# A change to a kernel

A Trainium2 kernel in raw Bass. Each change is traced through the code before it is run; then its result is given, and at the end why.

## The inputs

From the reference program:

~~~python
D_MODEL = 1024
BATCH = 1
SEQ = 512
DEPTH = 4
CHUNK = 64
N_META = 16
N_MIXERS = 4
EPS = 1e-6
NEG_INF = -1e30
ROPE_BASE = 10000.0
Q_BLOCK = 128
MLA_HEADS = 8
MLA_NOPE = 128
MLA_ROPE = 64
MLA_V = 128
MLA_QK = MLA_NOPE + MLA_ROPE
MLA_Q_LORA = 384
MLA_KV_LORA = 256
HGRN_EXPAND = 128
HGRN_HEADS = D_MODEL // HGRN_EXPAND
HGRN_DK = HGRN_EXPAND
HGRN_DV = D_MODEL // HGRN_HEADS
HGRN_CHUNK = 16
S5_GROUP = 16
S5_GROUPS = D_MODEL // S5_GROUP
S5_STATE = 64
S5_DT_MIN = 1e-3
S5_DT_MAX = 1e-1
RET_HEADS = 4
RET_DK = D_MODEL // RET_HEADS
RET_DV = 2 * RET_DK
FFN_HIDDEN = 2816
CONV_WIDTH = 3
N_MLA_L = (DEPTH + 3) // 4
N_HGRN_L = (DEPTH + 2) // 4
N_S5_L = (DEPTH + 1) // 4
N_RET_L = DEPTH // 4
kernel_name = "chunk_causal_hybrid_trunk"
F32 = jnp.float32
~~~

The reference program's inputs, by name, type and shape:

~~~text
x: float32 [1, 512, 1024]
meta_tokens: float32 [16, 1024]
norm_mix_g: float32 [4, 1024]
norm_ffn_g: float32 [4, 1024]
mla_w_down: float32 [1, 1024, 704]
mla_cq_norm_g: float32 [1, 384]
mla_ckv_norm_g: float32 [1, 256]
mla_w_uq: float32 [1, 384, 1536]
mla_w_ukv: float32 [1, 256, 2048]
mla_q_head_g: float32 [1, 192]
mla_k_head_g: float32 [1, 192]
mla_w_o: float32 [1, 1024, 1024]
hgrn_w_in: float32 [1, 1024, 4096]
hgrn_lb_logits: float32 [4, 1024]
hgrn_o_norm_g: float32 [1, 128]
hgrn_w_o: float32 [1, 1024, 1024]
s5_lam_re: float32 [1, 64, 64]
s5_lam_im: float32 [1, 64, 64]
s5_log_dt: float32 [1, 64]
s5_b_re: float32 [1, 64, 64, 16]
s5_b_im: float32 [1, 64, 64, 16]
s5_c_re: float32 [1, 64, 16, 64]
s5_c_im: float32 [1, 64, 16, 64]
s5_d: float32 [1, 1024]
s5_w_glu: float32 [1, 1024, 2048]
ret_w_in: float32 [1, 1024, 6144]
ret_gn_g: float32 [1, 2048]
ret_w_o: float32 [1, 2048, 1024]
ffn_w_up: float32 [4, 1024, 5632]
ffn_conv_w: float32 [4, 3, 5632]
ffn_conv_b: float32 [4, 5632]
ffn_w_down: float32 [4, 2816, 1024]
~~~

## The kernel

This version passes the check below. Parts that the changes do not touch are left out, as marked.

~~~python
from contextlib import ExitStack
import concourse.bass as bass
from concourse import mybir
F32 = mybir.dt.float32
F32R = mybir.dt.float32r
ALU = mybir.AluOpType
ACT = mybir.ActivationFunctionType
AX = mybir.AxisListType
P = 128
D = 1024
DT = D // P
SEQ, META = 512, 16
T = SEQ + META
HALF = T // 2
# ... lines 15 to 21 left out
QUARTER = T // 4
# ... lines 23 to 25 left out
LAST = "root"
HEADS = 8
NOPE, ROPE, VDIM = 128, 64, 128
QK = NOPE + ROPE
QL, KVL = 384, 256
FFN = 2816
KT = FFN // P
DOWN = (8, 7, 7)
RH, RDK, RDV = 4, 256, 512
S5P = 64
SUBLAYERS = ["mla", "ffn0", "hgrn", "ffn1", "s5", "ffn2", "ret", "ffn3"]
MLA_TILES = 6 + 2 + 7 + 22 * 7 + 15 + DT
HGRN_TILES = 16 * HEADS + DT
S5_TILES = 2 * DT
RET_TILES = 12 + 3 * (24 + DT) + 12 + DT
LAST_TILES = {"ffn": 1 + 2 * KT, "mla": 1 + MLA_TILES - DT, "hgrn": 1 + HGRN_TILES - DT, "s5": S5_TILES - DT, "ret": 1 + RET_TILES - DT}
CONSTS = 48
class Order:
    def __init__(self, sem, names, start=0):
        self.sem, self.names, self.start = sem, list(names), start
        self.index = {n: k for k, n in enumerate(self.names)}
        assert len(self.index) == len(self.names)
        self.at = 0
    def one(self, name):
        assert self.names[self.at] == name, (self.names[self.at], name)
        self.at = (self.at + 1) % len(self.names)
        return 1
    def step(self, name):
        self.one(name)
        return self.sem
    def done(self, name, round_=0):
        return round_ * len(self.names) + (self.start + self.index[name] + 1)
def plan(stages):
    units = {"mla": 30, "hgrn": 40, "s5": 2 * DT, "ret": 16 * RH, "ffn": 2 * KT + 3 * DT}
    tiles = {"mla": MLA_TILES, "hgrn": HGRN_TILES, "s5": S5_TILES, "ret": RET_TILES, "ffn": 2 * KT + DT}
# ... lines 61 to 67 left out
def trunk(nc, a, stages):
    at, n_units = plan(stages)
    n_units += 4 * DEBUG
    first = SUBLAYERS.index(stages[0])
    layer0 = min(int(s[3]) for s in stages if s[:3] == "ffn") if any(s[:3] == "ffn" for s in stages) else 0
    ctx = ExitStack()
    with ctx:
        def sem(name):
            return ctx.enter_context(nc.semaphore(name))
        place = [nc.sbuf_base + (-nc.sbuf_base) % 32]
        def sb(name, shape, dt=F32, at=None):
# ... lines 79 to 82 left out
            if at is None:
# ... lines 84 to 99 left out
        ident = sb("ident", [P, P])
# ... lines 101 to 107 left out
        assert place[0] <= nc.sbuf_usable_end, place[0]
# ... lines 109 to 113 left out
        tile_free = sem("tile_free")
# ... lines 115 to 118 left out
        norm_pe_done = Order(sem("norm_pe"), ["sums", "spread"])
# ... lines 120 to 130 left out
        def tile(g):
            return ps[:, g % 4, :, 0:HALF]
        def flat(g):
            return ps[:, g % 4].rearrange("p a b -> p (a b)")
        def halves(x):
            return x.rearrange("p (a b) -> p a b", a=2)
# ... lines 137 to 156 left out
        def project(pe, out, slot, b0, x, start, stop, inc=None, before={}):
            n = len(x)
            for k in range(n):
                if k in before:
                    pe.wait_ge(*before[k])
                for p, (w, v) in enumerate(((0, 0), (0, 1), (1, 0))):
                    for q in range(2):
                        mm = pe.matmul(out[:, q], wr[:, slot, w, b0 + k], x[k][v][:, q * HALF:(q + 1) * HALF],
                                       start=start and k == 0 and p == 0, stop=stop and k == n - 1 and p == 2)
            if inc is not None:
                mm.then_inc(inc, 1)
        def split_tiles(t, ks):
            return [(t[:, k, 0], t[:, k, 1]) for k in ks]
        def sums_pe(pe, g, col, srcs):
            for j, (src, rows) in enumerate(srcs):
                for q in range(4):
                    mm = pe.matmul(flat(g)[32 * q:32 * q + 32, col:col + QUARTER], ones[0:rows, 0:32],
                                   src[0:rows, q * QUARTER:(q + 1) * QUARTER],
                                   start=j == 0, stop=j == len(srcs) - 1, tile_position=(0, 32 * q))
            return mm
# ... lines 177 to 185 left out
            def one(name, ins, wait=True):
                ins.then_inc(o.sem, o.one((pre, name)))
                if wait:
                    dve.wait_ge(o.sem, o.done((pre, name), r))
# ... lines 190 to 207 left out
        def norm_sum_pe(pe, n, g):
# ... lines 209 to 212 left out
            sums_pe(pe, g, SUMS, [(sqsum[:], P)]).then_inc(norm_pe_done.sem, norm_pe_done.one("sums"))
        def norm_spread_pe(pe, n, g):
            pe.wait_ge(norm_dve_done.sem, norm_dve_done.done(("n", LAST), n))
            spread_pe(pe, g, rstd[:, 0:QUARTER]).then_inc(norm_pe_done.sem, norm_pe_done.one("spread"))
# ... lines 217 to 223 left out
        def norm_dve(dve, n, g, scratch=ub[:, 1, 2:]):
            dve.wait_ge(norm_pe_done.sem, norm_pe_done.done("sums", n))
# ... lines 226 to 228 left out
            dve.tensor_copy(halves(rstd[:]), tile(g)).then_inc(tile_free, 1)
# ... lines 230 to 264 left out
        def out_dve(dve, n, u0, g0):
            for m in range(DT):
                dve.wait_ge(unit_done, u0 + m + 1)
                dve.tensor_tensor(halves(h[:, m]), tile(g0 + m), halves(h[:, m]), ALU.add).then_inc(tile_free, 1)
# ... lines 269 to 280 left out
        def ffn_pe(pe, n, layer, u0, g0):
            x = split_tiles(xs, range(DT))
            ug, gg = u0, g0 + 1
            def up(s, i):
                pe.wait_ge(lo_ready, ug + s + 1 + i * 4)
                pe.wait_ge(tile_free, gg + s - 3 + i * 4)
                project(pe, tile(gg + s), (ug + s) % RING, 0, x, True, True, unit_done)
            first_tiles_pe(pe, n, u0, g0)
            for s in range(2, 4):
                up(s, 0)
            with pe.Fori(1, KT // 2) as i:
                for s in range(4):
                    up(s, i)
# ... lines 294 to 297 left out
            with pe.Fori(0, DT // 4) as i:
                for m in range(4):
                    pe.wait_ge(tile_free, gg + m - 3 + i * 4)
                    k0 = 0
                    for j, nb in enumerate(DOWN):
                        u = ug + 3 * m + j
                        pe.wait_ge(lo_ready, u + 1 + i * 12)
                        project(pe, tile(gg + m), u % RING, 0, split_tiles(hid, range(k0, k0 + nb)),
                                j == 0, j == 2, unit_done, {k - k0: w for k, w in late.items()})
                        k0 += nb
        def ffn_dve(dve, n, layer, u0, g0, last):
# ... lines 309 to 313 left out
            with dve.Fori(0, KT // 2) as i:
                for j in range(2):
                    for s in range(2):
# ... lines 317 to 319 left out
                        dve.tensor_tensor(halves(ub[:, s, 2:]), tile(gg + q), halves(rstd[:]), ALU.mult)\
# ... lines 321 to 340 left out
            def down(m, i):
# ... lines 342 to 347 left out
            if setup:
                for m in range(DT):
                    down(m, 0)
                    setup[3](dve, m)
            else:
                with dve.Fori(0, DT // 4) as i:
                    for m in range(4):
                        down(m, i)
# ... lines 356 to 405 left out
        def mla(n, u0, g0):
# ... lines 407 to 410 left out
            qn, qr, kn, kr = (parity(k) for k in range(4))
            vt = [work[:, 10 * j + 4:10 * j + 6].rearrange("p a b -> p (a b)") for j in range(2)]
            krot, sqkr, tab, misc = (work[:, k] for k in (6, 7, 8, 9))
            par, stat = misc[:, 0:16], misc[:, 16:96]
            sqn, sqr, rg, rt, vfm = (work[:, k] for k in range(20, 25))
            sqk = work[:, 17]
            fac = work[:, 16]
            scratch = work[:, 18:20].rearrange("p a b -> p (a b)")
            roots = work2[:, 10 * T:10 * T + 2 * QUARTER]
            prob = [work[:, 26 + k] for k in range(2)]
            pt = [scr[:, 2 * k:2 * k + 2].rearrange("p a b -> p (a b)") for k in range(2)]
            lat = [work[:, 20 + k] for k in range(6)]
# ... lines 423 to 441 stand in the diff
                          [("norm", t) for t in (0, 1, 3)] + ["gain", "up", "down", "turned"])
# ... lines 443 to 453 stand in the diff
            a_act = Order(sem("mla_a_act"), [({"S": "exp", "T": "copy", "O": "hi"}[k], b) for k, b in A_SEQ
                                             if (k, b) != ("T", QB)])
            a_pe = Order(sem("mla_a_pe"), A_SEQ)
            def rows(b):
                return P if b < QB else META
            def keys(b):
# ... lines 460 to 483 stand in the diff
                    pe.wait_ge(lo_ready, u0 + t + 1)
                    pe.wait_ge(tile_free, g0 + 1 + t - 3)
                    project(pe, tile(g0 + 1 + t), (u0 + t) % RING, 0, split_tiles(xs, range(DT)), True, True, unit_done)
                for k, (a0, a1, _) in enumerate(groups):
                    g = g0 + 7 + k
                    pe.wait_ge(tile_free, g - 3)
                    pe.wait_ge(l_act.sem, l_act.done(("square", a1 - 1)))
                    sums_pe(pe, g, SUMS, [(lsq[t], P) for t in range(a0, a1)]).then_inc(l_pe.sem, l_pe.one(f"sum{k}"))
                for k in range(2):
                    pe.wait_ge(l_dve.sem, l_dve.done((k, LAST)))
                    spread_pe(pe, g0 + 7 + k, lroots[k]).then_inc(l_pe.sem, l_pe.one(f"spread{k}"))
# ... lines 495 to 501 stand in the diff
                        project(pe, tile(g), u % RING, 0, cq, True, True, p_pe.step(s))
                    elif s == "qr":
                        project(pe, tile(g), u % RING, 3, cq, True, True, unit_done)
                    elif s == "kn":
                        pe.wait_ge(lo_ready, u + 2 + i * 4)
# ... lines 507 to 518 stand in the diff
                        k = int(s == "spreadk")
                        pe.wait_ge(p_dve.sem, p_dve.done(("f", LAST), h0) + i * 2 * len(p_dve.names))
                        spread_pe(pe, g, roots[:, k * QUARTER:(k + 1) * QUARTER]).then_inc(p_pe.sem, p_pe.one(s))
                def attend(s, j, h0, i, g):
                    k, b = s
                    pe.wait_ge(tile_free, g - 3 + i * W2)
                    R, K = rows(b), keys(b)
                    q0 = META + b * P if b < QB else 0
                    if k == "S":
                        pe.wait_ge(p_dve.sem, p_dve.done("kr", h0) + i * 2 * len(p_dve.names))
                        for c0, c1 in ((0, min(K, 512)), (512, K)):
                            if c0 < c1:
                                pe.matmul(flat(g)[0:R, c0:c1], qn[j][:, q0:q0 + R], kn[j][:, c0:c1], start=True, stop=False)
                                mm = pe.matmul(flat(g)[0:R, c0:c1], qr[j][0:ROPE, q0:q0 + R], kr[j][0:ROPE, c0:c1],
                                               start=False, stop=True)
                    elif k == "T":
                        pe.wait_ge(a_dve.sem, a_dve.done(("prob", b), h0) + i * 2 * len(a_dve.names))
                        for t in range(b + 1 if b < QB else 0):
                            pe.transpose(flat(g)[:, t * P:t * P + R], prob[b % 2][0:R, META + t * P:META + (t + 1) * P],
                                         ident[0:R, 0:R])
                        if b < QB:
                            mm = pe.transpose(flat(g)[0:META, 512:512 + R], prob[b % 2][0:R, 0:META], ident[0:R, 0:R])
                        else:
# ... lines 542 to 548 stand in the diff
                                      start=t == 0, stop=False)
                        mm = pe.matmul(flat(g)[:, 0:R], vt[j][0:META, 512:512 + P], pt[b % 2][0:META, 512:512 + R],
                                       start=b == QB, stop=True)
                    mm.then_inc(a_pe.sem, a_pe.one(s))
                walk(None, proj, attend, pe)
                pe.wait_ge(tile_free, gO)
# ... lines 555 to 565 stand in the diff
                    g = g0 + 1 + t
                    dve.wait_ge(unit_done, u0 + t + 1)
                    dve.tensor_tensor(halves(lat[t]), tile(g), halves(rstd[:]), ALU.mult).then_inc(tile_free, 1)
                dve.wait_ge(consts_in, 32)
                for k, (a0, a1, width) in enumerate(groups):
                    dve.wait_ge(l_pe.sem, l_pe.done(f"sum{k}"))
                    mean_rsqrt(dve, g0 + 7 + k, [SUMS], width, lroots[k], scratch, l_dve, k)
                for k, (a0, a1, width) in enumerate(groups):
                    dve.wait_ge(l_pe.sem, l_pe.done(f"spread{k}"))
                    for t in range(a0, a1):
                        ins = dve.scalar_tensor_tensor(halves(lat[t]), halves(lat[t]), par[:, t:t + 1], tile(g0 + 7 + k),
# ... lines 577 to 582 left out
                dve.tensor_scalar(lat[5], lat[5], par[:, G_KR:G_KR + 1], None, ALU.mult).then_inc(l_dve.sem, l_dve.one("gain"))
                dve.wait_ge(l_dve.sem, l_dve.done("gain"))
                turn(dve, krot, lat[5], scr[:, 1], l_dve, 0)
                dve.wait_ge(l_pool.sem, l_pool.done(("lo", 4)))
                def proj(s, j, h0, i, g):
                    D2 = len(p_dve.names) * 2
                    if s == "qn" or s == "kn":
                        a_ = "sqqn" if s == "qn" else "sqkn"
# ... lines 591 to 597 stand in the diff
                        dve.wait_ge(tile_free, g + 1 + i * W2)
                        turn(dve, qr[j], rg, rt, p_dve, h0, i * D2)
# ... lines 600 to 610 stand in the diff
                        dve.wait_ge(p_pe.sem, p_pe.done(s, h0) + i * 2 * len(p_pe.names))
                        dve.tensor_tensor(halves(qr[j])[0:ROPE], halves(qr[j])[0:ROPE], tile(g)[0:ROPE], ALU.mult)\
                           .then_inc(p_dve.sem, p_dve.one("qr"))
                        dve.tensor_tensor(halves(qn[j]), halves(qn[j]), tile(g), ALU.mult).then_inc(tile_free, 1)
                        dve.wait_ge(tile_free, g + 1 + i * W2)
                    else:
                        dve.wait_ge(p_pe.sem, p_pe.done(s, h0) + i * 2 * len(p_pe.names))
                        dve.tensor_copy(halves(fac), tile(g)).then_inc(tile_free, 1)
                        dve.wait_ge(tile_free, g + 1 + i * W2)
                        dve.tensor_tensor(kn[j], kn[j], fac, ALU.mult).then_inc(p_dve.sem, p_dve.one("kn"))
                        dve.tensor_tensor(kr[j][0:ROPE], krot[0:ROPE], fac[0:ROPE], ALU.mult)\
                           .then_inc(p_dve.sem, p_dve.one("kr"))
                        dve.wait_ge(p_dve.sem, p_dve.done("kr", h0) + i * D2)
                def attend(s, j, h0, i, g):
                    k, b = s
                    R, K = rows(b), keys(b)
                    A2 = 2 * len(a_dve.names)
                    if k == "S":
                        st = stat[0:R, 8 * b:8 * b + 4]
                        dve.wait_ge(a_pe.sem, a_pe.done(s, h0) + i * 2 * len(a_pe.names))
                        if b < QB:
                            dve.memset(flat(g)[0:64, K - 64:K], NEG).then_inc(a_dve.sem, a_dve.one(("mask", b)))
                            dve.wait_ge(a_dve.sem, a_dve.done(("mask", b), h0) + i * A2)
                        dve.reduce_max(st[:, 0:1], flat(g)[0:R, 0:K], AX.X).then_inc(a_dve.sem, a_dve.one(("max", b)))
                        dve.wait_ge(a_dve.sem, a_dve.done(("max", b), h0) + i * A2)
                        dve.tensor_scalar(st[:, 1:2], st[:, 0:1], -SCALE, None, ALU.mult)\
                           .then_inc(a_dve.sem, a_dve.one(("bias", b)))
                        dve.wait_ge(a_act.sem, a_act.done(("exp", b), h0) + i * 2 * len(a_act.names))
                        dve.reciprocal(st[:, 3:4], st[:, 2:3]).then_inc(tile_free, 1)
                        dve.wait_ge(tile_free, g + 1 + i * W2)
                        dve.tensor_scalar(prob[b % 2][0:R, 0:K], prob[b % 2][0:R, 0:K], st[:, 3:4], None, ALU.mult)\
                           .then_inc(a_dve.sem, a_dve.one(("prob", b)))
                    elif k == "T":
                        dve.wait_ge(a_pe.sem, a_pe.done(s, h0) + i * 2 * len(a_pe.names))
                        if b < QB:
                            dve.wait_ge(a_act.sem, a_act.done(("copy", b), h0) + i * 2 * len(a_act.names))
                        dve.tensor_copy(pt[b % 2][0:META, 512:512 + R], flat(g)[0:META, 512:512 + R]).then_inc(tile_free, 1)
                    else:
                        q0 = META + b * P if b < QB else 0
                        dve.wait_ge(a_act.sem, a_act.done(("hi", b), h0) + i * 2 * len(a_act.names))
                        hi = hid[:, bass.ds(h0 + 2 * i, 1), 0, q0:q0 + R].rearrange("p a b -> p (a b)")
                        lo = hid[:, bass.ds(h0 + 2 * i, 1), 1, q0:q0 + R].rearrange("p a b -> p (a b)")
                        dve.tensor_tensor(lo, flat(g)[:, 0:R], hi.bitcast(F32), ALU.subtract).then_inc(tile_free, 1)
                walk(None, proj, attend, dve)
                out_dve(dve, n + 1, uO, gO)
            def turn(dve, dst, src, tmp, o, r, off=0):
                dve.tensor_tensor(tmp[0:ROPE], src[ROPE:P], tab[ROPE:P], ALU.mult).then_inc(o.sem, o.one("up"))
                dve.tensor_tensor(dst[0:ROPE], src[0:ROPE], tab[0:ROPE], ALU.mult).then_inc(o.sem, o.one("down"))
                dve.wait_ge(o.sem, o.done("down", r) + off)
                dve.tensor_tensor(dst[0:ROPE], dst[0:ROPE], tmp[0:ROPE], ALU.add).then_inc(o.sem, o.one("turned"))
                dve.wait_ge(o.sem, o.done("turned", r) + off)
            def act_(act):
                act.dma_start(tab, a["mla_tab"]).then_inc(consts_in, 16)
                act.dma_start(par[:, 0:9], a["mla_par"]).then_inc(consts_in, 16)
                for t in range(6):
# ... lines 666 to 669 left out
                    else:
                        act.activation(sqkr[0:ROPE], lat[t][0:ROPE], ACT.Square).then_inc(l_act.sem, l_act.one(("square", t)))
# ... lines 672 to 677 left out
                def proj(s, j, h0, i, g):
                    u = uH + 2 * h0
                    A2 = 2 * len(p_act.names)
                    if s == "qn":
                        round_unit(act, u + AHEAD, i, 4)
                        act.wait_ge(p_pe.sem, p_pe.done(s, h0) + i * 2 * len(p_pe.names))
                        act.activation(halves(sqn), tile(g), ACT.Square).then_inc(p_act.sem, p_act.one("sqqn"))
                    elif s == "qr":
                        act.wait_ge(unit_done, u + 1 + i * 4)
                        act.activation(sqr[0:ROPE].rearrange("p (a b) -> p a b", a=2), tile(g)[0:ROPE], ACT.Square)\
                            .then_inc(p_act.sem, p_act.one("sqqr"))
                    elif s == "kn":
                        round_unit(act, u + 1 + AHEAD, i, 4)
                        act.wait_ge(p_pe.sem, p_pe.done(s, h0) + i * 2 * len(p_pe.names))
                        act.activation(halves(sqk), tile(g), ACT.Square).then_inc(p_act.sem, p_act.one("sqkn"))
                def attend(s, j, h0, i, g):
                    k, b = s
                    R, K = rows(b), keys(b)
                    if k == "S":
                        st = stat[0:R, 8 * b:8 * b + 4]
                        act.wait_ge(a_dve.sem, a_dve.done(("bias", b), h0) + i * 2 * len(a_dve.names))
                        act.wait_ge(a_pe.sem, PROB_READ(b, h0) + i * 2 * len(a_pe.names))
                        act.activation(prob[b % 2][0:R, 0:K], flat(g)[0:R, 0:K], ACT.Exp, bias=st[:, 1:2], scale=SCALE,
                                       accum_out=st[:, 2:3]).then_inc(a_act.sem, a_act.one(("exp", b)))
                    elif k == "T" and b < QB:
                        act.wait_ge(a_pe.sem, a_pe.done(s, h0) + i * 2 * len(a_pe.names))
                        act.activation(pt[b % 2][:, 0:P * (b + 1)], flat(g)[:, 0:P * (b + 1)], ACT.Copy)\
                            .then_inc(a_act.sem, a_act.one(("copy", b)))
                    elif k == "O":
                        q0 = META + b * P if b < QB else 0
                        act.wait_ge(a_pe.sem, a_pe.done(s, h0) + i * 2 * len(a_pe.names))
                        hi = hid[:, bass.ds(h0 + 2 * i, 1), 0, q0:q0 + R].rearrange("p a b -> p (a b)")
                        act.activation(hi, flat(g)[:, 0:R], ACT.Copy).then_inc(a_act.sem, a_act.one(("hi", b)))
                walk(None, proj, attend, act)
# ... lines 712 to 728 left out
        def hgrn(n, u0, g0):
            C, NC = 16, T // 16
            names = ("q16", "kinv", "kt16", "q32", "k32", "q64", "k64", "q128", "k128", "vfm", "gate", "qraw", "sigq",
                     "fg", "kk", "G", "E", "Ei", "Et", "graw", "sigg", "o", "sqo", "ms", "fac", "masks")
            b_ = {x: work[:, k] for k, x in enumerate(names)}
            vt = work[:, 26:28].rearrange("p a b -> p (a b)")
# ... lines 735 to 744 left out
            root = b_["ms"][:, 0:QUARTER]
            P_SEQ = ["f", "q", "e1", "e2", "i", "e3", "e4", "g", "e5"]
            A_SEQ = ["VK", "M", ("S", 0), "OM", ("S", 1), ("O", 0), ("S", 2), ("O", 1), ("S", 3), ("O", 2), ("O", 3),
                     "Q", "N", "F"]
            X_SEQ = ["VK", "M", "f'", ("S", 0), "q'", "OM", "e1'", ("S", 1), ("O", 0), ("S", 2), "e2'",
                     ("O", 1), ("S", 3), "i'", ("O", 2), "e3'", ("O", 3), "Q", "e4'", "g'", "N", "F", "e5'"]
            NO_TILE = ("e1", "e2", "e3", "e4", "e5", "Q", "F")
            def numbered(seq, g):
                out = []
                for s in seq:
# ... lines 755 to 758 left out
            prologue, gX = numbered(P_SEQ, g0 + 1)
            body, gX1 = numbered(X_SEQ, gX)
            PER = gX1 - gX
            assert PER % 4 == 0
            epilogue, gO = numbered(A_SEQ, gX + PER * (HEADS - 1))
            assert gO + DT == g0 + 1 + HGRN_TILES, (gO + DT - g0 - 1)
            uO = u0 + 4 * HEADS
            UNIT_OF = {"f": 0, "q": 1, "i": 2, "g": 3}
            def walk(eng, project_, attend):
                for s, _, g in prologue:
                    project_(s, 0, 0, g)
                with eng.Fori(0, HEADS - 1) as i:
                    for s, next_, g in body:
                        if next_:
                            project_(s, 1, i, g)
                        else:
                            attend(s, 0, i, g)
                for s, _, g in epilogue:
                    attend(s, HEADS - 1, 0, g)
            consts_in = sem("hgrn_consts")
            c_dve = Order(sem("hgrn_c_dve"), ["m1", "m2", "max", "sub0", "sub1", "sub2", "sub3", "s1", "s2", "sum", "rec",
                                              "lb", "lb1"])
            c_act = Order(sem("hgrn_c_act"), ["exp"])
            p_act = Order(sem("hgrn_p_act"), ["sigf", "sigq", "ln", "E", "Ei", "Et", "q32", "k32", "q64", "k64",
# ... lines 783 to 785 left out
            a_pe = Order(sem("hgrn_a_pe"), A_SEQ[:-1])
            a_dve = Order(sem("hgrn_a_dve"),
                          ["vtm", "ktm", ("mk", 0), ("at", 0), "om", ("mk", 1), ("at", 1), ("st", 0), ("mk", 2), ("at", 2),
                           ("st", 1), ("at", 3), ("st", 2), "o3"] + [("f", s) for s in RSQRT[1:]] + ["gated"])
            a_act = Order(sem("hgrn_a_act"), ["vt", "sqo", "hi"])
            a_pool = Order(sem("hgrn_a_pool"), ["lo"], start=1)
            def pe_(pe):
# ... lines 793 to 800 left out
                def attend(s, r, i, g):
                    if s == "F":
                        return
                    if s == "Q":
                        pe.wait_ge(a_act.sem, a_act.done("sqo", r + i))
                        sums_pe(pe, g_of(("O", QB - 1), g), SUMS, [(b_["sqo"], P)]).then_inc(a_pe.sem, a_pe.one(s))
# ... lines 807 to 809 left out
                    if s == "VK":
                        pe.wait_ge(p_dve.sem, p_dve.done("k128", r + i))
                        pe.wait_ge(p_act.sem, p_act.done("k128m", r + i))
# ... lines 813 to 851 left out
                pe.wait_ge(a_pool.sem, a_pool.done("lo", HEADS - 1))
                out_pe(pe, uO, gO, split_tiles(hid, range(HEADS)))
            def g_of(s, g):
                seq = epilogue if g >= gX + PER * (HEADS - 1) else body
                return [x for t, next_, x in seq if t == s and not next_][0]
            def dve_(dve):
# ... lines 858 to 884 left out
                def proj(s, r, i, g):
                    R = r + i
                    if s in UNIT_OF:
                        dst = {"f": "fg", "q": "qraw", "i": "vfm", "g": "graw"}[s]
                        dve.wait_ge(unit_done, u0 + 4 * r + UNIT_OF[s] + 1 + i * 4)
                        dve.tensor_tensor(halves(b_[dst]), tile(g), halves(rstd[:]), ALU.mult).then_inc(tile_free, 1)
                    elif s == "e1":
                        dve.wait_ge(p_act.sem, p_act.done("sigf", R))
# ... lines 893 to 897 left out
                    elif s == "e2":
                        dve.wait_ge(p_act.sem, p_act.done("ln", R))
# ... lines 900 to 905 left out
                    elif s == "e3":
                        dve.wait_ge(p_act.sem, p_act.done("Et", R))
# ... lines 908 to 912 left out
                    elif s == "e5":
                        dve.wait_ge(p_act.sem, p_act.done("sigg", R))
                        tt(b_["gate"], b_["graw"], b_["sigg"], ALU.mult, "gate")
                        dve.wait_ge(p_dve.sem, p_dve.done("gate", R))
                    elif s == "e4":
# ... lines 918 to 925 left out
                        for lv, (w, src, dst) in enumerate(((16, ("q16", "kt16"), ("q32", "k32")),
# ... lines 927 to 929 left out
                            if lv:
                                dve.wait_ge(p_act.sem, p_act.done(src[1], R))
# ... lines 932 to 936 left out
                def attend(s, r, i, g):
                    R = r + i
                    f = flat(g)
                    if s == "VK":
                        dve.wait_ge(a_act.sem, a_act.done("vt", R))
                        dve.tensor_copy(kt[:, 0:512], f[:, 512:1024]).then_inc(tile_free, 1)
                    elif s == "M":
                        dve.wait_ge(a_pe.sem, a_pe.done(s, R))
                        dve.tensor_copy(vt[0:META, 512:640], f[0:META, 0:P]).then_inc(a_dve.sem, a_dve.one("vtm"))
# ... lines 946 to 994 left out
            def act_(act):
# ... lines 996 to 1005 left out
                def proj(s, r, i, g):
# ... lines 1007 to 1009 left out
                    if s in ("f", "q", "g"):
                        act.wait_ge(tile_free, g + 1 + i * PER)
                        src = {"f": "fg", "q": "qraw", "g": "graw"}[s]
                        dst = {"f": "fg", "q": "sigq", "g": "sigg"}[s]
# ... lines 1014 to 1022 left out
                    elif s == "e4":
                        act.wait_ge(p_dve.sem, p_dve.done("kt16", R))
                        for w, src, dst in ((16, ("q16", "kt16"), ("q32", "k32")), (32, ("q32", "k32"), ("q64", "k64")),
                                            (64, ("q64", "k64"), ("q128", "k128"))):
                            if w > 16:
                                act.wait_ge(p_dve.sem, p_dve.done(src[1], R))
                                act.wait_ge(p_act.sem, p_act.done(src[1], R))
# ... lines 1030 to 1032 left out
                def attend(s, r, i, g):
                    R = r + i
                    if s == "VK":
                        act.wait_ge(a_pe.sem, a_pe.done(s, R))
                        f(vt[:, 0:512], flat(g)[:, 0:512], ACT.Copy, "vt", a_act)
                    elif s == "Q":
                        act.wait_ge(a_dve.sem, a_dve.done("o3", R))
                        f(b_["sqo"], b_["o"], ACT.Square, "sqo", a_act)
                    elif s == "F":
                        act.wait_ge(a_dve.sem, a_dve.done("gated", R))
                        hi = hid[:, bass.ds(R, 1), 0].rearrange("p a b -> p (a b)")
                        f(hi, b_["fac"], ACT.Copy, "hi", a_act)
                walk(act, proj, attend)
                out_act(act, n + 1, uO)
            def pool_(pool):
                pool.sem_inc(a_pool.sem, 1)
# ... lines 1049 to 1051 left out
                def attend(s, r, i, g):
                    if s == "F":
                        pool.wait_ge(a_act.sem, a_act.done("hi", r + i))
                        hi = hid[:, bass.ds(r + i, 1), 0].rearrange("p a b -> p (a b)")
                        lo = hid[:, bass.ds(r + i, 1), 1].rearrange("p a b -> p (a b)")
                        pool.tensor_tensor(lo, b_["fac"], hi.bitcast(F32), ALU.subtract)\
                            .then_inc(a_pool.sem, a_pool.one("lo"))
# ... lines 1059 to 1061 left out
        def s5(n, u0, g0):
# ... lines 1063 to 1065 left out
            NC = T // C
# ... lines 1067 to 1086 left out
            S = [spare[:, (12 + 2 * k) * T:(14 + 2 * k) * T] for k in range(2)]
            scr_ = scr[:].rearrange("p a b -> p (a b)")
            turned, crossed = (scr_[:, 2 * k * T:2 * (k + 1) * T] for k in range(2))
# ... lines 1090 to 1106 left out
            gO = g0 + 1
# ... lines 1108 to 1133 left out
            def pe_(pe):
# ... lines 1135 to 1170 left out
                def outputs(t):
# ... lines 1172 to 1175 left out
                    for i in range(C):
                        col = (i % 2) * NC
# ... lines 1178 to 1200 left out
                for m in range(2 * DT):
                    pe.wait_ge(lo_ready, u0 + m + 1)
                    pe.wait_ge(tile_free, gO + m - 3)
# ... lines 1204 to 1306 left out
                        dve.tensor_tensor(out, in0, in1, op).then_inc(c_dve.sem, c_dve.one(("T", lv, k, x)))
                        if x in (1, 2, 4, 5):
                            dve.wait_ge(c_dve.sem, c_dve.done(("T", lv, k, x)))
# ... lines 1310 to 1330 left out
            def dve_(dve):
                norm_dve(dve, n, g0, scr[:, 0, 32:])
                dve.wait_ge(consts_in, 48)
                def one(o, name, ins):
                    ins.then_inc(o.sem, o.one(name))
# ... lines 1336 to 1395 left out
                for m in range(DT):
# ... lines 1397 to 1401 left out
                    dve.tensor_tensor(halves(gated), tile(val), halves(work[:, 8 + m % 2]), ALU.mult).then_inc(tile_free, 1)
# ... lines 1403 to 1412 left out
            def act_(act):
# ... lines 1414 to 1456 left out
                for m in range(DT):
                    round_unit(act, u0 + 2 * m + AHEAD)
                    if m >= 2:
                        act.wait_ge(tile_free, gO + 2 * m - 3)
                    act.wait_ge(unit_done, u0 + 2 * m + 2)
                    act.activation(halves(work[:, 8 + m % 2]), tile(gO + 2 * m + 1), ACT.Sigmoid).then_inc(o_act, 1)
# ... lines 1463 to 1494 left out
        def ret(n, u0, g0):
# ... lines 1496 to 1501 left out
            vfm = [work[:, 12 + t] for t in range(4)]
# ... lines 1503 to 1512 left out
            PROJ = ["q0", "q1", "k0", "k1"] + [f"v{t}" for t in range(4)] + [f"g{t}" for t in range(4)]
# ... lines 1514 to 1517 left out
            PER = len(HEAD) + DT
            assert PER % 4 == 0
            END = ["VA", "VB", "VM", "SM", "S01", "S23", "w0", "w1", "O0", "O1", "O2", "O3", "w2", "w3", "MEAN", "w4", "w5",
                   "VAR", "w6", "w7"]
            gX = g0 + 1 + len(PROJ)
            gE = gX + PER * (RH - 1) - DT
            gO = gE + len(END)
            assert gO + DT == g0 + 1 + RET_TILES, gO + DT - g0 - 1
            uX, uO = u0 + 12, u0 + 12 + 16 * (RH - 1)
            def walk(eng, project_, attend, out):
                for k, s in enumerate(PROJ):
                    project_(s, 0, 0, u0 + k, g0 + 1 + k)
                def sums(i):
                    for k, s in enumerate(HEAD):
                        if s[-1] == "'":
                            project_(s[:-1], 1, i, uX + UNIT[s[:-1]], gX + k)
                        else:
                            attend(s, 0, i, gX + k, HEAD)
# ... lines 1536 to 1550 left out
            p_act = Order(sem("ret_p_act"), [f"silu{t}" for t in range(4)])
# ... lines 1552 to 1559 left out
            def pe_(pe):
# ... lines 1561 to 1570 left out
                def spread(R, g):
                    pe.wait_ge(a_dve.sem, a_dve.done(("f", LAST), R))
                    spread_pe(pe, g, fac[:, 0:QUARTER]).then_inc(a_pe.sem, a_pe.one("SPREAD"))
                def attend(s, r, i, g, seq):
# ... lines 1575 to 1599 left out
                    elif s[0] == "O":
                        t = int(s[1])
                        d = slice(t * P, (t + 1) * P)
                        if t == 0:
                            pe.wait_ge(tile_free, g_of("S23", g, seq) + 1 + i * PER)
# ... lines 1605 to 1628 left out
            def dve_(dve):
                norm_dve(dve, n, g0)
                def one(order, name, ins):
                    ins.then_inc(order.sem, order.one(name))
# ... lines 1633 to 1643 left out
                def proj(s, r, i, u, g):
                    R = r + i
                    dst = {"q0": ra, "q1": rb, "k0": ra, "k1": rb}.get(s)
                    if dst is None:
                        dst = (vfm if s[0] == "v" else gate)[int(s[1])]
# ... lines 1649 to 1651 left out
                    dve.tensor_tensor(halves(dst), tile(g), halves(rstd[:]), ALU.mult).then_inc(tile_free, 1)
# ... lines 1653 to 1658 left out
                def attend(s, r, i, g, seq):
# ... lines 1660 to 1685 left out
                    elif s == "MEAN":
                        dve.tensor_scalar(halves(mu), tile(g), 1.0 / RDV, None, ALU.mult).then_inc(tile_free, 1)
# ... lines 1688 to 1700 left out
                def finish(dve, R, g, i):
                    dve.wait_ge(p_act.sem, p_act.done("silu3", R))
                    dve.wait_ge(a_pe.sem, a_pe.done("SPREAD", R))
                    for t in range(4):
                        col = gn[:, 4 * R + t:4 * R + t + 1] if isinstance(R, int) else gn[:, bass.ds(R * 4 + t, 1)]
# ... lines 1706 to 1714 left out
                def out(m, r, i, u, g):
# ... lines 1716 to 1719 left out
                    dve.tensor_tensor(halves(h[:, m]), tile(g), halves(h[:, m]), ALU.add).then_inc(tile_free, 1)
# ... lines 1721 to 1733 left out
            def act_(act):
# ... lines 1735 to 1752 left out
                def attend(s, r, i, g, seq):
                    R = r + i
                    if s in ("VA", "VB"):
                        act.wait_ge(a_pe.sem, a_pe.done(s, R))
                        f(vtok[:, 2 * (s == "VB")], flat(g)[:, 0:512], ACT.Copy, s)
                        if s == "VA" and r == 0:
                            act.wait_ge(p_dve.sem, p_dve.done("k2", R))
                            act.dma_start(tab, a["ret_tab"][bass.ds(i + 1, 1)].rearrange("a p c t -> p (a c) t"))\
                               .then_inc(tab_in, 16)
                    elif s == "MEAN":
                        for t in range(4):
                            act.wait_ge(a_dve.sem, a_dve.done(f"d{t}", R))
                            f(scr[:, t], o[t], ACT.Square, f"sq{t}")
# ... lines 1766 to 1825 left out
        def _(dve):
            dve.sem_inc(tile_free, 4)
# ... lines 1828 to 1864 left out
        def _(pool):
            pool.sem_inc(up_pool.sem, 1)
# ... lines 1867 to 1876 left out
def _mla_units(z):
    import numpy as np
    down = np.asarray(z["mla_w_down"][0])
    k1, k2 = np.split(down[:, QL + KVL:], 2, 1)
    down = _blocks(np.concatenate([down[:, :QL + KVL], k1, k2, k2, k1], 1))
# ... lines 1882 to 1912 left out
def _hgrn_arrays(z):
# ... lines 1914 to 1920 left out
    par = np.concatenate([_cols(z["hgrn_o_norm_g"][0]), np.zeros((P, 3)), logits], 1)
# ... lines 1922 to 1952 left out
def _ret_arrays(z):
# ... lines 1954 to 1957 left out
    for h in range(RH):
        up = (1.0 - 2.0 ** (-5 - h)) ** t
        down = RDK ** -0.5 / up
# ... lines 1961 to 1968 left out
def _blocks(w):
    import numpy as np
    K, M = w.shape
# ... lines 1972 to 1981 left out
def _stream(stages, z):
    out = []
    for s in stages:
        kind = "ffn" if s[:3] == "ffn" else s
        if kind == "ffn":
            n = int(s[3])
            up, down = _blocks(z["ffn_w_up"][n]), _blocks(z["ffn_w_down"][n])
# ... lines 1989 to 2021 left out
    h0 = _np.concatenate([z["meta_tokens"], z["x"][0]], 0).T
# ... lines 2023 to 2030 left out
~~~

## The check

Each version is built for the chip and then run in the instruction-level simulator with its race detector on. The run must end, and the outputs must be finite and agree with the reference within bounds. A version can fail by a data race, a semaphore race, a deadlock, NaN or inf, wrong values, a read of memory that it has not written, or a refusal by the build. The simulator fills memory that was never written with NaN and refuses most reads of bytes that still belong to an earlier tile.

## Change 1, to the kernel above

~~~diff
--- before.py
+++ after.py
@@ -423,19 +423,23 @@
             lsq = [work[:, 10 + k] for k in range(5)]
             lroots = [work[:, 15, 0:QUARTER], work[:, 17, 0:QUARTER]]
             groups = ((0, 3, QL), (3, 5, KVL))
-            SUM_Q, SUM_K = 512 + P, 512 + P + QUARTER
+            SUM_Q, SUM_K = HALF, 512 + HALF
             G_Q, G_QR, G_K, G_KR = 5, 6, 7, 8
-            P_SEQ = ["qn", "qr", "kn", "vv", "sum", "spreadq", "spreadk"]
+            P_SEQ = ["qn", "qr", "kn", "sum", "vv", "spreadq", "vt", "spreadk"]
             A_SEQ = [("S", 0), ("S", 1), ("T", 0), ("S", 2), ("O", 0), ("T", 1), ("S", 3), ("T", 2), ("S", 4),
                      ("O", 1), ("T", 3), ("O", 2), ("T", 4), ("O", 3), ("O", 4)]
-            X_SEQ = [("S", 0), ("S", 1), "qn", ("T", 0), ("S", 2), "qr", ("O", 0), "kn", ("T", 1), ("S", 3),
-                     "vv", ("T", 2), ("S", 4), ("O", 1), "sum", ("T", 3), ("O", 2), ("T", 4), "spreadq",
-                     "spreadk", ("O", 3), ("O", 4)]
+            X_SEQ = [("S", 0), ("S", 1), "qn", ("T", 0), ("S", 2), "qr", ("O", 0), "kn", ("T", 1), "sum", ("S", 3),
+                     "vv", ("T", 2), ("S", 4), "spreadq", ("O", 1), "vt", ("T", 3), "spreadk", ("O", 2), ("T", 4),
+                     ("O", 3), ("O", 4)]
+            def tile_of(seq, k):
+                k = seq.index("kn") if seq[k] == "sum" else k
+                return k - (k > seq.index("sum"))
+            P_TILES, X_TILES = len(P_SEQ) - 1, len(X_SEQ) - 1
             gP = g0 + 1 + 6 + 2
-            gX = gP + len(P_SEQ)
+            gX = gP + P_TILES
             uH = u0 + 6
             uO = uH + 2 * HEADS
-            gO = gX + len(X_SEQ) * (HEADS - 1) + len(A_SEQ)
+            gO = gX + X_TILES * (HEADS - 1) + len(A_SEQ)
             assert gO + DT == g0 + 1 + MLA_TILES
             consts_in = sem("mla_consts")
             l_dve = Order(sem("mla_l_dve"), [(k, s) for k in range(2) for s in RSQRT] +
@@ -443,11 +447,11 @@
             l_act = Order(sem("mla_l_act"), [("square", t) for t in range(6)] + [("hi", t) for t in range(5)])
             l_pool = Order(sem("mla_l_pool"), [("lo", t) for t in range(5)])
             l_pe = Order(sem("mla_l_pe"), ["sum0", "sum1", "spread0", "spread1"])
-            p_dve = Order(sem("mla_p_dve"), ["up", "down", "turned", "vt", "vtm"] +
+            p_dve = Order(sem("mla_p_dve"), ["up", "down", "turned", "gained"] +
                           [("f", s) for s in ["mean0"] + NEWTON + ["root"]] +
-                          ["qr", "kn", "kr"])
+                          ["qr", "vt", "kn", "kr"])
             p_act = Order(sem("mla_p_act"), ["sqqn", "sqqr", "sqkn"])
-            p_pe = Order(sem("mla_p_pe"), ["qn", "kn", "sum", "spreadq", "spreadk"])
+            p_pe = Order(sem("mla_p_pe"), ["qn", "kn", "sum", "spreadq", "vt", "spreadk"])
             a_dve = Order(sem("mla_a_dve"), [x for k, b in A_SEQ for x in
                                              {"S": ([("mask", b)] if b < QB else []) + [("max", b), ("bias", b)],
                                               "T": [], "O": []}[k] + ([("prob", b)] if k == "S" else [])])
@@ -460,24 +464,25 @@
                 return META + P * (b + 1) if b < QB else META
             def walk(head, project, attend, at_):
                 for k, s in enumerate(P_SEQ):
-                    project(s, 0, 0, 0, gP + k)
+                    project(s, 0, 0, 0, gP + tile_of(P_SEQ, k))
                 with at_.Fori(0, (HEADS - 2) // 2) as i:
                     for j in range(2):
                         for k, s in enumerate(X_SEQ):
-                            g = gX + len(X_SEQ) * j + k
+                            g = gX + X_TILES * j + tile_of(X_SEQ, k)
                             if isinstance(s, tuple):
                                 attend(s, j, j, i, g)
                             else:
                                 project(s, 1 - j, j + 1, i, g)
                 for k, s in enumerate(X_SEQ):
-                    g = gX + len(X_SEQ) * (HEADS - 2) + k
+                    g = gX + X_TILES * (HEADS - 2) + tile_of(X_SEQ, k)
                     if isinstance(s, tuple):
                         attend(s, 0, HEADS - 2, 0, g)
                     else:
                         project(s, 1, HEADS - 1, 0, g)
                 for k, s in enumerate(A_SEQ):
-                    attend(s, 1, HEADS - 1, 0, gX + len(X_SEQ) * (HEADS - 1) + k)
-            W2 = 2 * len(X_SEQ)
+                    attend(s, 1, HEADS - 1, 0, gX + X_TILES * (HEADS - 1) + k)
+            W2 = 2 * X_TILES
+            assert W2 % 4 == 0
             def pe_(pe):
                 first_tiles_pe(pe, n, u0, g0)
                 for t in range(2, 6):
@@ -495,7 +500,8 @@
                 pe.wait_ge(l_pool.sem, l_pool.done(("lo", 4)))
                 cq, ckv = split_tiles(xs, range(3)), split_tiles(xs, range(3, 5))
                 def proj(s, j, h0, i, g):
-                    pe.wait_ge(tile_free, g - 3 + i * W2)
+                    if s != "sum":
+                        pe.wait_ge(tile_free, g - 3 + i * W2)
                     u = uH + 2 * h0
                     if s == "qn":
                         pe.wait_ge(lo_ready, u + 1 + i * 4)
@@ -507,12 +513,15 @@
                         project(pe, tile(g), (u + 1) % RING, 0, ckv, True, True, p_pe.step(s))
                     elif s == "vv":
                         project(pe, tile(g), (u + 1) % RING, 2, ckv, True, True, unit_done)
-                    elif s == "sum":
+                    elif s == "vt":
                         pe.wait_ge(tile_free, vv_at(g) + 1 + i * W2)
                         for b in range(QB):
                             pe.transpose(flat(g)[:, b * P:(b + 1) * P], vfm[:, META + b * P:META + (b + 1) * P], ident[:])
-                        pe.transpose(flat(g)[0:META, 512:512 + P], vfm[:, 0:META], ident[:])
+                        pe.transpose(flat(g)[0:META, 512:512 + P], vfm[:, 0:META], ident[:])\
+                            .then_inc(p_pe.sem, p_pe.one("vt"))
+                    elif s == "sum":
                         pe.wait_ge(p_act.sem, p_act.done("sqkn", h0) + i * 2 * len(p_act.names))
+                        pe.wait_ge(p_dve.sem, p_dve.done("gained", h0) + i * 2 * len(p_dve.names))
                         sums_pe(pe, g, SUM_Q, [(sqn, P), (sqr, ROPE)])
                         sums_pe(pe, g, SUM_K, [(sqk, P), (sqkr, ROPE)]).then_inc(p_pe.sem, p_pe.one("sum"))
                     else:
@@ -542,7 +551,7 @@
                             mm = pe.matmul(flat(g)[:, 512:512 + R], prob[b % 2][0:R, 0:P], ident[0:R, 0:R],
                                            start=True, stop=True)
                     else:
-                        pe.wait_ge(p_dve.sem, p_dve.done("vtm", h0) + i * 2 * len(p_dve.names))
+                        pe.wait_ge(p_dve.sem, p_dve.done("kr", h0) + i * 2 * len(p_dve.names))
                         pe.wait_ge(tile_free, t_at(g, b) + 1 + i * W2)
                         for t in range(b + 1 if b < QB else 0):
                             pe.matmul(flat(g)[:, 0:R], vt[j][:, t * P:(t + 1) * P], pt[b % 2][:, t * P:t * P + R],
@@ -555,11 +564,12 @@
                 out_pe(pe, uO, gO, split_tiles(hid, range(HEADS)))
             def vv_at(g):
                 if g < gX:
-                    return g - (P_SEQ.index("sum") - P_SEQ.index("vv"))
-                return g - (X_SEQ.index("sum") - X_SEQ.index("vv"))
+                    return g - (P_SEQ.index("vt") - P_SEQ.index("vv"))
+                return g - (X_SEQ.index("vt") - X_SEQ.index("vv"))
             def t_at(g, b):
-                seq = X_SEQ if g < gX + len(X_SEQ) * (HEADS - 1) else A_SEQ
-                return g - (seq.index(("O", b)) - seq.index(("T", b)))
+                if g >= gX + X_TILES * (HEADS - 1):
+                    return g - (A_SEQ.index(("O", b)) - A_SEQ.index(("T", b)))
+                return g - (tile_of(X_SEQ, X_SEQ.index(("O", b))) - tile_of(X_SEQ, X_SEQ.index(("T", b))))
             def dve_(dve):
                 norm_dve(dve, n, g0)
                 for t in range(6):
@@ -591,7 +601,11 @@
                         col = G_Q if s == "qn" else G_K
                         dst = qn[j] if s == "qn" else kn[j]
                         dve.wait_ge(p_act.sem, p_act.done(a_, h0) + i * 2 * len(p_act.names))
-                        dve.tensor_scalar(halves(dst), tile(g), par[:, col:col + 1], None, ALU.mult).then_inc(tile_free, 1)
+                        gained = dve.tensor_scalar(halves(dst), tile(g), par[:, col:col + 1], None, ALU.mult)
+                        if s == "qn":
+                            gained.then_inc(tile_free, 1)
+                        else:
+                            gained.then_inc(p_dve.sem, p_dve.one("gained"))
                     elif s == "qr":
                         dve.wait_ge(p_act.sem, p_act.done("sqqr", h0) + i * 2 * len(p_act.names))
                         dve.tensor_scalar(halves(rg), tile(g), par[:, G_QR:G_QR + 1], None, ALU.mult).then_inc(tile_free, 1)
@@ -600,11 +614,12 @@
                     elif s == "vv":
                         dve.wait_ge(unit_done, uH + 2 * h0 + 2 + i * 4)
                         dve.tensor_copy(halves(vfm), tile(g)).then_inc(tile_free, 1)
+                    elif s == "vt":
+                        dve.wait_ge(p_pe.sem, p_pe.done("vt", h0) + i * 2 * len(p_pe.names))
+                        dve.tensor_copy(vt[j][:, 0:512], flat(g)[:, 0:512]).then_inc(p_dve.sem, p_dve.one("vt"))
+                        dve.tensor_copy(vt[j][0:META, 512:512 + P], flat(g)[0:META, 512:512 + P]).then_inc(tile_free, 1)
                     elif s == "sum":
                         dve.wait_ge(p_pe.sem, p_pe.done("sum", h0) + i * 2 * len(p_pe.names))
-                        dve.tensor_copy(vt[j][:, 0:512], flat(g)[:, 0:512]).then_inc(p_dve.sem, p_dve.one("vt"))
-                        dve.tensor_copy(vt[j][0:META, 512:512 + P], flat(g)[0:META, 512:512 + P])\
-                           .then_inc(p_dve.sem, p_dve.one("vtm"))
                         mean_rsqrt(dve, g, [SUM_Q, SUM_K], QK, roots, scratch, p_dve, "f", h0 + 2 * i,
                                    free=g + 1 + i * W2)
                     elif s == "spreadq":
~~~

### Trace

1. The hunks, in order.
   - SUM_Q and SUM_K move to 264 and 776. "sum" leaves its own tile for kn's, and "vt" becomes a stage with its own tile. tile_of, P_TILES and X_TILES replace the lengths.
   - p_dve loses "vtm", gains "gained", and "vt" moves after "qr". p_pe gains "vt".
   - walk numbers its tiles with tile_of, and W2 = 2 * X_TILES.
   - PE: "sum" skips the tile_free wait, the transposes move to "vt", and "sum" waits for "gained".
   - PE: O waits for "kr" instead of "vtm". vv_at and t_at are rewritten.
   - DVE: kn increments p_dve "gained" instead of tile_free. The vt copies move to "vt", and tile_free is left to mean_rsqrt in "sum".

2. Tile totals. P_SEQ has 8 entries, so P_TILES = 7. X_SEQ has 23 entries, so X_TILES = 22, W2 = 44 and W2 % 4 == 0. MLA_TILES still counts 7 + 22 * 7 + 15, so both asserts hold.
   - In P_SEQ the tiles are qn 0, qr 1, kn 2, sum 2, vv 3, spreadq 4, vt 5, spreadk 6.
   - In X_SEQ they are kn 7, T1 8, sum 7, S3 9, vv 10, T2 11, S4 12, spreadq 13, O1 14, vt 15, T3 16, spreadk 17, O2 18, T4 19, O3 20, O4 21.
   - vv_at subtracts 6 - 4 = 2 in the prologue (5 to 3) and 16 - 11 = 5 in the body (15 to 10). Both are right. t_at for b = 1 gives 14 - 8 = 6, also right.

3. Do the new sum columns fit? kn's product fills columns 0:264 and 512:776. SUM_Q covers 264:396 in the first bank, and SUM_K covers 776:908 in the second, short of 1024. The start flag clears the bits of a whole bank by quadrant, as the Trainium skill's page "PSUM — Partial Sum Buffer" states, but it leaves the data. kn's accumulation has ended by then, so nothing is lost. PE also waits for ACT ("sqkn") and DVE ("gained") to finish reading kn's tile before the sums write, so no engine shares those banks at that point.

4. Is the Order bookkeeping consistent? DVE issues up, down, turned (qr), gained (kn), the "f" names (sum), qr (spreadq), vt, then kn and kr (spreadk). That matches the new p_dve list. PE issues qn, kn, sum, spreadq, vt, spreadk, which matches p_pe. No assert in `one` fires on the printed lines.

5. Does the "kr" wait in O cover vt? The second vt copy increments tile_free. DVE's later wait in spreadk, `dve.wait_ge(tile_free, g + 1 + i * W2)` with a larger g, includes that count, and "kr" is issued after it. O is therefore ordered after both copies.

6. Does tile_free still mean "all tiles below this number are free"? The consumer rule is `pe.wait_ge(tile_free, g - 3 + i * W2)`, which stands for the freeing of tile g - 4, the previous user of ring slot g % 4. It relies on frees coming in tile order.
   - The prologue: DVE runs kn and then sum with nothing between. Tile 2 is freed before vv's tile 3, so the order holds.
   - The body: DVE runs kn, T1, sum. kn (tile 7) no longer increments. T1 (tile 8) does: `dve.tensor_copy(pt[b % 2][0:META, 512:512 + R], ...).then_inc(tile_free, 1)`. Only then does sum read tile 7.
   - Let G be the number of X tile 0 of some trip. Tiles below G + 7 are free before kn, so tile_free is G + 7. After T1 it is G + 8, with tile G + 7 still in use. After sum's free it is G + 9.

7. Who uses the early count? T2 is tile G + 11, in slot (G + 11) % 4 = (G + 7) % 4, which is kn's slot. PE waits there for G + 11 - 3 = G + 8. T1's increment supplies exactly that value, before sum's DVE read. Can another wait place PE's T2 after that read?
   - Between sum and T2, PE runs S3 and vv. S3 waits for G + 6 on tile_free and for "kr" of the head being attended, which is from the earlier head.
   - vv waits for G + 7 and has no other printed wait.
   - T2 waits for a_dve ("prob", 2), which DVE issues in S2 (index 4), before kn.
   - PE's own "sum" increment only starts the DVE read and says nothing about its end.
   So no wait places T2 after the read.

8. What do the two accesses touch? T2 transposes into `flat(g)[:, t * P:t * P + R]` for t = 0, 1, 2, which is columns 0:384, and into `flat(g)[0:META, 512:512 + R]`. mean_rsqrt reads SUM_Q at 264:396 and SUM_K at 776:908 of the same slot. Columns 264:384 overlap byte for byte, and both banks are shared. The page "PSUM — Partial Sum Buffer" says that a TensorE write and a VectorE read of one bank and quadrant at once is a collision. Nothing printed orders the pair, although S3 and vv put some PE work between them. This happens in every body trip, j = 0 and j = 1 for i = 0 to 2, and again in the unrolled X after the loop.

9. Does mean_rsqrt's own wait suffer? The call passes `free=g + 1 + i * W2`, which is G + 8 in the body. T1 has already brought tile_free to G + 8, and sum's own free makes it G + 9. If the function waits on `free` after its freeing operation, that wait passes without covering it, so a DVE write followed by a DVE read of the statistics would be unguarded. Its body is left out, so this counts only as support. The page "VectorE: DVE Perf Modes" does state that the drain does not make such a read safe.

10. The remaining places, briefly.
   - sqn and sqk are rewritten by ACT after the next head's p_pe "qn" and "kn", which come after sum on PE.
   - vfm is rewritten after the next head's vv unit, likewise later on PE than vt's transposes.
   - All printed tile_free increments in this sublayer come from DVE in program order and total one per tile. No count falls short, so a deadlock is not indicated, and the totals return to step after sum.

11. Weighing. The arithmetic of tiles, columns and Orders holds. The order of frees does not: T1's free stands in for kn's tile, so PE's T2 may overwrite and collide with the bank that DVE still reads in "sum". The missing ordering is present on every trip of the body, whatever the timing. Values may well come out right when DVE is quick, so the expected first report is a data race.

Verdict before the run: it fails with a data race (chance of passing: 5 in 100).

### Result

The version failed with a data race.

~~~text
RaceCondition: Single-core race (core 0)
READ(work_63) without proper synchronization with prior op WRITE(work_63) which is DVE instruction #123, but this READ is only synchronized with DVE instructions through #122.
Prior Instruction I-11711 : DVE TensorScalarPtr wait:S[mla_p_pe]>=R[DVE_tmp_11708] out=[dt.float32@work_63_set+9504:[[14784, 128], [1, 132]]] in=[dt.float32@ps_set+3336:[[4096, 128], [1, 132]], 0.005208333333333333, 0.000001] op0=AluOpType.mult reverse0=False op1=AluOpType.add reverse1=False apply_transpose=False is_tensor_scalar_addr=False is_scalar_tensor_tensor=False is_tensor_tensor_scan=False negate_second_output=False  update:S[mla_p_dve]++1
Current Instruction I-11716 : DVE TensorCopy wait:S[tile_free]>=R[DVE_tmp_11713] out=[dt.float32@work_63_set+10032:[[14784, 128], [1, 264]]] in=[dt.int32@work_63_set+9504:[[14784, 128], [1, 264]]]  update:S[mla_p_dve]++1
~~~

## Trying a fix

Steps 6 and 9 found it. The loop's mean0 write of 132 words at work_63+9504 is DVE #123; the 264-word TensorCopy waits on tile_free, whose count T1, likely #122, already supplied. "sum" must precede T1, which also cures the PSUM overwrite of step 7.

~~~diff
--- before.py
+++ after.py
@@ -429,5 +429,5 @@
             A_SEQ = [("S", 0), ("S", 1), ("T", 0), ("S", 2), ("O", 0), ("T", 1), ("S", 3), ("T", 2), ("S", 4),
                      ("O", 1), ("T", 3), ("O", 2), ("T", 4), ("O", 3), ("O", 4)]
-            X_SEQ = [("S", 0), ("S", 1), "qn", ("T", 0), ("S", 2), "qr", ("O", 0), "kn", ("T", 1), "sum", ("S", 3),
+            X_SEQ = [("S", 0), ("S", 1), "qn", ("T", 0), ("S", 2), "qr", ("O", 0), "kn", "sum", ("T", 1), ("S", 3),
                      "vv", ("T", 2), ("S", 4), "spreadq", ("O", 1), "vt", ("T", 3), "spreadk", ("O", 2), ("T", 4),
                      ("O", 3), ("O", 4)]
~~~

With "sum" directly after "kn", DVE frees tile G + 7 before T1 frees G + 8, so the wait for G + 8 needs the statistics' own increment and T2 waits for it too. tile_of still gives 7 to both and 8 to T1; the totals, vv_at and t_at keep their values. No wait of "sum" needs T1, so no deadlock should arise. A second fault in the left-out lines remains the main risk. Chance of passing: 90 in 100.

The patched version passed the check.

The pass confirms that frees in tile order satisfy the check; it was not run on a chip. It does not single out the instruction taken for #122, nor test the T2 collision alone. That the wait needs the statistics' own increment rests on the left-out body of `mean_rsqrt`. The patch cures the fault but gives up T1's place between kn and "sum". `"sum" must precede T1` is too strong: placing "kn" directly before "sum", after T1, is another candidate, untested.

## Why change 1 failed

The rule, from the code: `tile_free` is a count, so a wait for `g + 1 + i * W2` means "tile g is freed" only if that tile's own free is within the count waited for. Frees in tile order ensure this. Before the change "sum" had a tile of its own, and each stage freed its tile before the next stage's free, so no increment could stand in for another.

A chip can be harmed. The Trainium skill's VectorE page says the drain does not make a same-engine read-after-write safe and that one intervening op removes the stale read. The named pair likely has the SUM_K scaling between, but that scaling's own output is then read next.

The trace in hindsight. The reported pair differs from the one ranked first. Step 11 expects PE's T2 against DVE's read of the bank, while the message names a DVE write and a DVE read of `scratch`.

Step 6 decides the case, and step 9 describes the reported pair but "counts only as support" because `mean_rsqrt` is left out. The result settles that doubt: the wait does pass early.

The T2 hazard of steps 7 and 8 recounts correctly, but was not run to a report. The patched version lacks it too: the free made by "sum" is now the one that brings the count to T2's G + 8.

To carry over. When two stages come to share one ring tile and the free moves to the later stage, list every increment of the counting semaphore between them. Any such increment can satisfy waits meant for the delayed free, including the engine's own wait on its own writes.
